# A change to a kernel

A Trainium2 kernel in Tile for eight cores. Each change is traced through the code before it is run; then its result is given, and at the end why.

## The inputs

From the reference program:

~~~python
D_MODEL = 2048
BATCH = 1
SEQ = 512
DEPTH = 1
HEAD_DIM = 64
FOX_HEADS = 8
SWA_HEADS = 8
SWA_KV_HEADS = 2
MOBA_HEADS = 8
FOX_WIDTH = FOX_HEADS * HEAD_DIM
SWA_WIDTH = SWA_HEADS * HEAD_DIM
SWA_KV_WIDTH = SWA_KV_HEADS * HEAD_DIM
MOBA_WIDTH = MOBA_HEADS * HEAD_DIM
Q_BLOCK = 128
SWA_WINDOW = 128
MOBA_BLOCK = 256
MOBA_TOPK = 3
MOBA_Q_CHUNK = 64
DEEPNORM_ALPHA = (2.0 * DEPTH) ** 0.25
DEEPNORM_BETA = (8.0 * DEPTH) ** -0.25
LN_EPS = 1e-5
FORGET_BIAS_INIT = 2.0
NEG_INF = -1e30
IN_SEGMENTS = (
    ("fox_q", FOX_WIDTH), ("fox_k", FOX_WIDTH), ("fox_v", FOX_WIDTH), ("fox_z", FOX_WIDTH), ("fox_f", FOX_HEADS),
    ("swa_q", SWA_WIDTH), ("swa_k", SWA_KV_WIDTH), ("swa_v", SWA_KV_WIDTH), ("swa_z", SWA_WIDTH),
    ("moba_q", MOBA_WIDTH), ("moba_k", MOBA_WIDTH), ("moba_v", MOBA_WIDTH), ("moba_z", MOBA_WIDTH),
    ("gate_fox", D_MODEL), ("gate_swa", D_MODEL), ("gate_moba", D_MODEL),
)
N_IN = sum(size for _, size in IN_SEGMENTS)
def setup_float32(seed: int = 0) -> dict:
    key = jax.random.key(0)
    ks = jax.random.split(key, 11)
    f32 = jnp.float32
    x = jax.random.normal(ks[0], (BATCH, SEQ, D_MODEL), f32)
    col_scale = jnp.concatenate([jnp.full((size,), DEEPNORM_BETA if name.endswith("_v") else 1.0, f32)
                                 for name, size in IN_SEGMENTS])
    forget_offset = jnp.concatenate([jnp.full((size,), FORGET_BIAS_INIT if name == "fox_f" else 0.0, f32)
                                     for name, size in IN_SEGMENTS])
    w_in = jax.random.normal(ks[1], (DEPTH, D_MODEL, N_IN), f32) * (D_MODEL ** -0.5) * col_scale
    b_in = 0.02 * jax.random.normal(ks[2], (DEPTH, N_IN), f32) + forget_offset
    swa_sinks = 0.5 * jax.random.normal(ks[3], (DEPTH, SWA_HEADS), f32)
    w_branch_fox = jax.random.normal(ks[4], (DEPTH, FOX_WIDTH, D_MODEL), f32) * (FOX_WIDTH ** -0.5) * DEEPNORM_BETA
    w_branch_swa = jax.random.normal(ks[5], (DEPTH, SWA_WIDTH, D_MODEL), f32) * (SWA_WIDTH ** -0.5) * DEEPNORM_BETA
    w_branch_moba = jax.random.normal(ks[6], (DEPTH, MOBA_WIDTH, D_MODEL), f32) * (MOBA_WIDTH ** -0.5) * DEEPNORM_BETA
    w_out = jax.random.normal(ks[7], (DEPTH, D_MODEL, D_MODEL), f32) * (D_MODEL ** -0.5) * DEEPNORM_BETA
    ln_gain = 1.0 + 0.02 * jax.random.normal(ks[8], (DEPTH, D_MODEL), f32)
    ln_bias = 0.02 * jax.random.normal(ks[9], (DEPTH, D_MODEL), f32)
    return {"x": x, "w_in": w_in, "b_in": b_in, "swa_sinks": swa_sinks,
            "w_branch_fox": w_branch_fox, "w_branch_swa": w_branch_swa, "w_branch_moba": w_branch_moba,
            "w_out": w_out, "ln_gain": ln_gain, "ln_bias": ln_bias}
def setup_float32(seed=0):
    import zlib
    import numpy as np
    out = dict(_drawn_inputs(seed))
    spreads = {}
    factors = {'b_in': 3.101,
     'swa_sinks': 8.0,
     'w_branch_swa': 3.345,
     'w_branch_moba': 2.983,
     'ln_gain': 8.207,
     'ln_bias': 7.974,
     'w_branch_fox': 5.018}
    for name, (base, spread) in spreads.items():
        noise = np.random.default_rng([zlib.crc32(name.encode()), seed]).standard_normal(out[name].shape)
        drawn = base * np.exp(spread * noise) if base else spread * noise
        out[name] = __import__('jax').numpy.asarray(drawn.astype(out[name].dtype))
    for name, factor in factors.items():
        out[name] = (out[name] * factor).astype(out[name].dtype)
    return out
def setup_inputs():
    return {k: jnp.asarray(v).astype(jnp.bfloat16) for k, v in setup_float32(0).items()}
~~~

## The kernel

This version passes the check below.

~~~python
import numpy as np
import concourse.bass as bass
from concourse import mybir
F32 = mybir.dt.float32
BF = mybir.dt.bfloat16
A = mybir.AluOpType
AF = mybir.ActivationFunctionType
D = 2048
S = 512
NK = 16
ALPHA = 2.0 ** 0.25
EPS = 1e-5
NEG = -1e30
GROUPS = [list(range(8))]
def input_shard_spec():
    return {}
def kernel(tc, ins, outs):
    nc = tc.nc
    x = ins["x"][0]
    w = ins["w_in"][0]
    b_in = ins["b_in"]
    out = outs[0][0]
    wkp = w.rearrange("(k p) n -> p k n", p=128)
    per_core = np.zeros((8, 8), np.float32)
    for c in range(8):
        per_core[c, 0] = 2.0 ** -(c + 1)
        per_core[c, 1] = NEG if c % 4 == 0 else 0.0
        per_core[c, 2:6] = [2.0 ** -(4 * (c // 4) + i + 1) for i in range(4)]
    per_core = nc.inline_tensor(per_core, name="per_core_tab")
    with tc.sbuf_pool(name="sb", bufs=1) as sb, tc.psum_pool(name="ps", bufs=1) as psp:
        BUFS = {"g": 2, "t": 3, "x": 2, "o": 1}
        def ps(tag, shape=(128, 512), dt=F32, name="bank"):
            return psp.tile(list(shape), dt, tag=tag, name=name, bufs=BUFS[tag])
        xs = [sb.tile([128, 4, 512], BF, name=f"xs{c}", tag=f"xs{c}") for c in range(4)]
        xT = sb.tile([128, NK, 128 + S], BF, name="xT")
        W = sb.tile([128, NK, 3, 2, 64], BF, name="W", tag="big16")
        Wvf = sb.tile([128, NK, 129], BF, name="Wvf")
        Wsq = [sb.tile([128, 4, 2, 256], BF, name=f"Wsq{c}", tag=f"wsq{c}") for c in range(4)]
        Wkv = sb.tile([128, NK, 128], BF, name="Wkv")
        Wg = sb.tile([128, NK, 3, 256], BF, name="Wg")
        Wb = sb.tile([128, 8, 256], BF, name="Wb")
        Wbs = sb.tile([128, 4, 256], BF, name="Wbs")
        Wo = sb.tile([128, 2, D], BF, name="Wo")
        still = sb.tile([128, 512], BF, name="still")
        nc.vector.memset(still[:], 0.0)
        idle = ps("o", name="idle")
        def warm(n):
            for _ in range(n):
                nc.tensor.matmul(idle[:], lhsT=still[:, 0:128], rhs=still[:], start=True, stop=True)
        warm(6)
        xv = x.rearrange("(t p) d -> p t d", p=128)
        def load_x(c, h, eng):
            cs = slice((c * 2 + h) * 256, (c * 2 + h + 1) * 256)
            eng.dma_start(out=xs[c][:, :, h * 256:h * 256 + 256], in_=xv[:, :, cs])
        load_x(0, 0, nc.sync)
        load_x(0, 1, nc.scalar)
        pid = nc.partition_id()
        grp = pid // 4
        blk_n = pid % 4
        ident = sb.tile([128, 128], BF, name="ident")
        nc.gpsimd.memset(ident[:], 0.0)
        nc.gpsimd.affine_select(out=ident[:], in_=ident[:], compare_op=A.not_equal, fill=1.0, base=0,
                                pattern=[[-1, 128]], channel_multiplier=1)
        wfox = w[:, 0:2048].rearrange("(k p) (g h d) -> p k g h d", p=128, g=4, h=8)
        wmob = w[:, 3336:5384].rearrange("(k p) (g h d) -> p k g h d", p=128, g=4, h=8)
        me = bass.ds(pid, 1)
        wgv = w[:, 5384:11528].rearrange("(k p) (g n) -> p k g n", p=128, g=3)
        cs = bass.ds(pid * 256, 256)
        def load_gate(g, n=2):
            for c in range(n):
                ks = slice(c * (NK // n), (c + 1) * (NK // n))
                nc.sync.dma_start(out=Wg[:, ks, g], in_=wgv[:, ks, g, cs])
        for c in range(4):
            ks = slice(c * 4, c * 4 + 4)
            if c:
                load_x(c, 0, nc.sync)
                load_x(c, 1, nc.scalar)
            nc.sync.dma_start(out=Wg[:, ks, 0], in_=wgv[:, ks, 0, cs])
            for i, g in enumerate((0, 1, 3)):
                nc.sync.dma_start(out=W[:, ks, i, 0, :], in_=wfox[:, ks, g, me, :])
                nc.scalar.dma_start(out=W[:, ks, i, 1, :], in_=wmob[:, ks, g, me, :])
        for c in range(2):
            ks = slice(c * 8, c * 8 + 8)
            nc.sync.dma_start(out=Wvf[:, ks, 0:64], in_=wfox[:, ks, 2, me, :])
            nc.scalar.dma_start(out=Wvf[:, ks, 64:128], in_=wmob[:, ks, 2, me, :])
        nc.sync.dma_start(out=Wvf[:, :, 128:129], in_=wkp[:, :, bass.ds(pid + 2048, 1)])
        g8 = sb.tile([8, 2, 256], BF, name="g8")
        for i, n in enumerate(("ln_gain", "ln_bias")):
            nc.gpsimd.dma_start(out=g8[:, i, :], in_=ins[n][0].rearrange("(c f) -> c f", c=8))
        spread = sb.tile([8, 128], BF, name="spread")
        nc.gpsimd.memset(spread[:], 0.0)
        sp3 = spread[:].rearrange("p (r c) -> p r c", c=8)
        nc.gpsimd.affine_select(out=sp3, in_=sp3, compare_op=A.not_equal, fill=1.0, base=0,
                                pattern=[[0, 16], [-1, 8]], channel_multiplier=1)
        bT = sb.tile([128, 3], BF, name="bT")
        bv = sb.tile([128, 129], BF, name="bv")
        bsq = sb.tile([128, 2, 2], BF, name="bsq")
        bkv = sb.tile([128, 2], BF, name="bkv")
        bg = sb.tile([128, 3, 2], BF, name="bg")
        pc = sb.tile([128, 8], F32, name="pc")
        sk = sb.tile([128, 4], BF, name="sk")
        bcol = lambda off, n: b_in[0, bass.ds(off, n)].unsqueeze(1)
        brow = lambda off, n: b_in[0, bass.ds(off, n)].partition_broadcast(128)
        for i, (o0, o1) in enumerate([(0, 3336), (512, 3848), (1536, 4872)]):
            nc.gpsimd.dma_start(out=bT[0:64, i:i + 1], in_=bcol(pid * 64 + o0, 64))
            nc.gpsimd.dma_start(out=bT[64:128, i:i + 1], in_=bcol(pid * 64 + o1, 64))
        nc.gpsimd.dma_start(out=bv[:, 0:64], in_=brow(pid * 64 + 1024, 64))
        nc.gpsimd.dma_start(out=bv[:, 64:128], in_=brow(pid * 64 + 4360, 64))
        nc.gpsimd.dma_start(out=bv[:, 128:129], in_=brow(pid + 2048, 1))
        nc.gpsimd.dma_start(out=pc[:], in_=per_core[me, :].squeeze(0).partition_broadcast(128))
        for i, o in enumerate((2056, 2824)):
            nc.gpsimd.dma_start(out=bsq[:, i, :], in_=b_in[0, bass.ds(grp * 256 + o, 256)].rearrange("(m p) -> p m", p=128))
        nc.gpsimd.dma_start(out=bkv[0:64, 0:1], in_=bcol(grp * 64 + 2568, 64))
        nc.gpsimd.dma_start(out=bkv[64:128, 0:1], in_=bcol(grp * 64 + 2568, 64))
        nc.gpsimd.dma_start(out=bkv[64:128, 1:2], in_=bcol(grp * 64 + 2696, 64))
        nc.gpsimd.dma_start(out=sk[:], in_=ins["swa_sinks"][0, bass.ds(grp * 4, 4)].partition_broadcast(128))
        for g in range(3):
            nc.gpsimd.dma_start(out=bg[:, g, :], in_=b_in[0, bass.ds(pid * 256 + 5384 + g * 2048, 256)].rearrange("(m p) -> p m", p=128))
        for c in range(2):
            ks = slice(c * 8, c * 8 + 8)
            for c2 in (2 * c, 2 * c + 1):
                for i, o in enumerate((2056, 2824)):
                    nc.sync.dma_start(out=Wsq[c2][:, :, i, :], in_=wkp[:, c2 * 4:c2 * 4 + 4, bass.ds(grp * 256 + o, 256)])
            for i, o in enumerate((2568, 2696)):
                nc.sync.dma_start(out=Wkv[:, ks, i * 64:i * 64 + 64], in_=wkp[:, ks, bass.ds(grp * 64 + o, 64)])
        load_gate(2)
        load_gate(1)
        hd = "(h d) c -> d h c"
        nc.sync.dma_start(out=Wb[0:64], in_=ins["w_branch_fox"][0].rearrange(hd, d=64)[:, :, cs])
        nc.sync.dma_start(out=Wb[64:128], in_=ins["w_branch_moba"][0].rearrange(hd, d=64)[:, :, cs])
        nc.sync.dma_start(out=Wbs[:], in_=ins["w_branch_swa"][0].rearrange("(t p) c -> p t c", p=128)[:, :, cs])
        nc.sync.dma_start(out=Wo[:], in_=ins["w_out"][0, cs, :].rearrange("(m p) e -> p m e", p=128))
        xr = sb.tile([128, 4, 256], BF, name="xr")
        nc.sync.dma_start(out=xr[:], in_=x.flatten().rearrange("(b s p f) -> s p b f", b=4, s=8, p=128)[me].squeeze(0))
        gb = [sb.tile([128, 256], F32, name=f"gb{i}") for i in range(2)]
        qf = sb.tile([128, 512], BF, name="qf")
        qm = sb.tile([128, 512], BF, name="qm")
        Vf = sb.tile([128, 4, 128], BF, name="Vf")
        Vm = sb.tile([128, 4, 128], BF, name="Vm")
        sq = sb.tile([128, 4, 128], BF, name="sq")
        Vs = sb.tile([128, 2, 2, 128], BF, name="Vs")
        svT = sb.tile([128, 256], BF, name="svT")
        nc.gpsimd.memset(xT[:, :, 0:128], 0.0)
        nc.gpsimd.memset(qf[64:128], 0.0)
        nc.gpsimd.memset(qm[0:64], 0.0)
        nc.gpsimd.memset(Vf[:, :, 64:128], 0.0)
        nc.gpsimd.memset(Vm[:, :, 0:64], 0.0)
        nc.gpsimd.memset(sq[:], 0.0)
        nc.gpsimd.memset(Vs[:], 0.0)
        nc.gpsimd.memset(svT[0:64], 0.0)
        causneg = sb.tile([128, 128], BF, name="causneg")
        nc.gpsimd.memset(causneg[:], 0.0)
        nc.gpsimd.affine_select(out=causneg[:], in_=causneg[:], compare_op=A.is_ge, fill=NEG, base=0,
                                pattern=[[-1, 128]], channel_multiplier=1)
        tri = sb.tile([128, 512], BF, name="tri")
        nc.gpsimd.memset(tri[:], 8.0)
        nc.gpsimd.affine_select(out=tri[:], in_=tri[:], compare_op=A.is_ge, fill=0.0, base=0,
                                pattern=[[1, 512]], channel_multiplier=-1)
        mb = sb.tile([128, 512], F32, name="mb", tag="mb")
        nc.gpsimd.iota(mb[:], pattern=[[8, 512]], base=-8 * 384, channel_multiplier=-8, allow_small_or_imprecise_dtypes=True)
        sd = sb.tile([128, 256], F32, name="sd")
        nc.gpsimd.iota(sd[:], pattern=[[8, 256]], base=-8 * 128, channel_multiplier=-8, allow_small_or_imprecise_dtypes=True)
        smask = sb.tile([128, 256], F32, name="smask")
        nc.gpsimd.memset(smask[:], 0.0)
        nc.gpsimd.affine_select(out=smask[:], in_=smask[:], compare_op=A.is_ge, fill=NEG, base=128,
                                pattern=[[-1, 256]], channel_multiplier=1)
        nc.gpsimd.affine_select(out=smask[:], in_=smask[:], compare_op=A.is_gt, fill=NEG, base=0,
                                pattern=[[1, 256]], channel_multiplier=-1)
        nc.vector.tensor_scalar(out=mb[:], in0=mb[:], scalar1=pc[:, 0:1], scalar2=None, op0=A.mult)
        nc.gpsimd.affine_select(out=mb[:], in_=mb[:], compare_op=A.is_ge, fill=NEG, base=384,
                                pattern=[[-1, 512]], channel_multiplier=1)
        blk = sb.tile([128, 128], F32, name="blk")
        nc.gpsimd.memset(blk[:], -1.0 / D)
        blk3 = blk[:].rearrange("p (r c) -> p r c", c=8)
        nc.gpsimd.affine_select(out=blk3, in_=blk3, compare_op=A.is_ge, fill=0.0, base=0,
                                pattern=[[-8, 16], [0, 8]], channel_multiplier=1)
        nc.gpsimd.affine_select(out=blk3, in_=blk3, compare_op=A.is_ge, fill=0.0, base=7,
                                pattern=[[8, 16], [0, 8]], channel_multiplier=-1)
        one = sb.tile([128, 1], F32, name="one")
        nc.gpsimd.memset(one[:], 1.0)
        eps = sb.tile([128, 2], F32, name="eps")
        nc.gpsimd.memset(eps[:], EPS)
        ida = sb.tile([128, 2, 128], BF, name="ida")
        nc.gpsimd.tensor_scalar(out=ida[:, 0], in0=ident[:], scalar1=ALPHA, scalar2=None, op0=A.mult)
        nc.vector.scalar_tensor_tensor(out=ida[:, 1], in0=ident[:], scalar=ALPHA, in1=ida[:, 0], op0=A.mult, op1=A.subtract)
        bTf = sb.tile([128, 3], F32, name="bTf")
        bh = sb.tile([128, 9], F32, name="bh")
        tg = sb.tile([128, 3, 2, 512], F32, name="tg")
        T = [ps("t", name=f"T{i}") for i in range(3)]
        def flip(k):
            xp = ps("x", [128, 4, 128], BF, name="xp")
            for t in range(4):
                nc.tensor.transpose(xp[:, t, :], xs[k // 4][:, t, k % 4 * 128:k % 4 * 128 + 128], ident[:])
            nc.vector.tensor_copy(xT[:, k, 128:640], xp[:].rearrange("p t f -> p (t f)"))
        def gate(g, m, k0=0, k1=NK, gp=None):
            gp = ps("g", name="gp") if gp is None else gp
            for k in range(k0, k1):
                nc.tensor.matmul(gp[:], lhsT=Wg[:, k, g, m * 128:(m + 1) * 128], rhs=xT[:, k, 128:640], start=k == 0, stop=k == NK - 1)
            if k1 == NK:
                i = 3 + g * 2 + m
                return nc.scalar.activation(tg[:, g, m], gp[:], AF.Tanh, bias=bh[:, i:i + 1], scale=0.5)
        g0 = [ps("g", name=f"g0{m}") for m in range(2)]
        def gates(k):
            if k < NK:
                for m in range(2):
                    gate(0, m, k, k + 1, g0[m])
        flip(0)
        flip(1)
        warm(1)
        gates(0)
        flip(2)
        gates(1)
        for k in range(NK):
            if k == 4:
                gbp = ps("o", [128, 2, 256], name="gbp")
                nc.tensor.matmul(gbp[:], lhsT=spread[:], rhs=g8[:], start=True, stop=True)
                for i in range(2):
                    nc.scalar.copy(gb[i][:], gbp[:, i])
            if k == 11:
                nc.vector.tensor_copy(bTf[:], bT[:])
                nc.vector.tensor_scalar(out=bh[:, 0:1], in0=bT[:, 2:3], scalar1=0.5, scalar2=None, op0=A.mult)
                nc.vector.tensor_scalar(out=bh[:, 1:3], in0=bsq[:, 1, :], scalar1=0.5, scalar2=None, op0=A.mult)
                nc.vector.tensor_scalar(out=bh[:, 3:9], in0=bg[:].rearrange("p a b -> p (a b)"), scalar1=0.5, scalar2=None, op0=A.mult)
            gates(k + 2)
            if k + 3 < NK:
                flip(k + 3)
            for i in range(3):
                nc.tensor.matmul(T[i][:], lhsT=W[:, k, i].rearrange("p a d -> p (a d)"), rhs=xT[:, k, 128:640], start=k == 0, stop=k == NK - 1)
        bsf = sb.tile([128, 6], F32, name="bsf")
        nc.vector.tensor_copy(bsf[:, 0:4], bsq[:].rearrange("p a b -> p (a b)"))
        nc.vector.tensor_copy(bsf[:, 4:5], bkv[:, 0:1])
        nc.vector.tensor_copy(bsf[64:128, 5:6], bkv[64:128, 1:2])
        skf = sb.tile([128, 2, 4], F32, name="skf")
        nc.vector.tensor_copy(skf[:, 0], sk[:])
        nc.vector.tensor_scalar(out=skf[:, 1], in0=sk[:], scalar1=8.0, scalar2=None, op0=A.mult)
        nc.vector.tensor_scalar(out=smask[:, 0:128], in0=smask[:, 0:128], scalar1=pc[:, 1:2], scalar2=None, op0=A.add)
        sbias = sb.tile([128, 4, 256], F32, name="sbias", tag="sbias")
        for i in range(4):
            nc.vector.scalar_tensor_tensor(out=sbias[:, i], in0=sd[:], scalar=pc[:, 2 + i:3 + i], in1=smask[:], op0=A.mult, op1=A.add)
        kT = sb.tile([128, 512], BF, name="kT")
        nc.vector.tensor_scalar(out=qm[64:128], in0=T[0][64:128], scalar1=bTf[64:128, 0:1], scalar2=None, op0=A.add)
        nc.scalar.activation(qf[0:64], T[0][0:64], AF.Identity, bias=bTf[0:64, 0:1])
        nc.vector.tensor_scalar(out=kT[:], in0=T[1][:], scalar1=bTf[:, 1:2], scalar2=None, op0=A.add)
        zt = sb.tile([128, 2, 512], F32, name="zt", tag="zt")
        nc.scalar.activation(zt[:, 0], T[2][:], AF.Tanh, bias=bh[:, 0:1], scale=0.5)
        nc.vector.tensor_scalar(out=zt[:, 1], in0=T[2][:], scalar1=bTf[:, 2:3], scalar2=None, op0=A.add)
        nc.vector.scalar_tensor_tensor(out=zt[:, 0], in0=zt[:, 0], scalar=1.0, in1=zt[:, 1], op0=A.add, op1=A.mult)
        fl = sb.tile([128, 6, 4], F32, name="fl")
        for t in range(4):
            vp = ps("g", [128, 129], name="vp")
            for k in range(NK):
                nc.tensor.matmul(vp[:], lhsT=xT[:, k, 128 + t * 128:256 + t * 128], rhs=Wvf[:, k], start=k == 0, stop=k == NK - 1)
            nc.vector.tensor_tensor(out=Vf[:, t, 0:64], in0=vp[:, 0:64], in1=bv[:, 0:64], op=A.add)
            nc.vector.tensor_tensor(out=Vm[:, t, 64:128], in0=vp[:, 64:128], in1=bv[:, 64:128], op=A.add)
            nc.vector.tensor_tensor(out=fl[:, 0, t:t + 1], in0=vp[:, 128:129], in1=bv[:, 128:129], op=A.add)
        mine = sb.tile([128, 768], BF, name="mine")
        every = sb.tile([128, 8, 768], BF, name="every")
        PTt = sb.tile([128, 2, 4, 512], BF, name="PTf", tag="ptf")
        PTf = {"f": PTt[:, 0], "m": PTt[:, 1]}
        PTs = sb.tile([128, 8, 128], BF, name="PTs")
        xsw = sb.tile([128, NK, 256], BF, name="xsw", tag="xsw")
        def softmax(at, sp, kn, bias, sink=None):
            L = at.tile([128, 512], F32, name="L")
            sm = at.tile([128, 4], F32, name="sm")
            nc.vector.tensor_tensor_reduce(out=L[:, 0:kn], in0=sp, in1=bias, scale=1.0, scalar=-3e38,
                                           op0=A.add, op1=A.max, accum_out=sm[:, 0:1])
            if sink is not None:
                nc.vector.tensor_scalar(out=sm[:, 1:2], in0=sm[:, 0:1], scalar1=sink[1], scalar2=-0.125, op0=A.max, op1=A.mult)
            else:
                nc.vector.tensor_scalar(out=sm[:, 1:2], in0=sm[:, 0:1], scalar1=-0.125, scalar2=None, op0=A.mult)
            P = at.tile([128, 512], BF, name="P")
            nc.scalar.activation(P[:, 0:kn], L[:, 0:kn], AF.Exp, bias=sm[:, 1:2], scale=0.125, accum_out=sm[:, 2:3])
            if sink is not None:
                nc.scalar.activation(sm[:, 3:4], sink[0], AF.Exp, bias=sm[:, 1:2])
                nc.vector.tensor_tensor(out=sm[:, 2:3], in0=sm[:, 2:3], in1=sm[:, 3:4], op=A.add)
            nc.vector.reciprocal(sm[:, 3:4], sm[:, 2:3])
            Pn = at.tile([128, 512], BF, name="Pn")
            nc.vector.tensor_scalar(out=Pn[:, 0:kn], in0=P[:, 0:kn], scalar1=sm[:, 3:4], scalar2=None, op0=A.mult)
            return Pn
        def logits(n, t):
            kn = (t + 1) * 128
            qs = slice(t * 128, kn)
            sp = ps("t", name="sp")
            if n == "f":
                nc.tensor.matmul(sp[:, 0:kn], lhsT=qf[:, qs], rhs=kT[:, 0:kn], start=True, stop=False)
                nc.tensor.matmul(sp[:, kn - 128:kn], lhsT=ident[:], rhs=causneg[:], start=False, stop=True)
            else:
                nc.tensor.matmul(sp[:, 0:kn], lhsT=qm[:, qs], rhs=kT[:, 0:kn], start=True, stop=True)
            return sp
        def attend(at, n, t, sp):
            kn = (t + 1) * 128
            bias = negc[:, 0:kn] if n == "f" else mb[:, 512 - kn:512]
            Pn = softmax(at, sp[:, 0:kn], kn, bias)
            pp = ps("x", [128, 4, 128], BF, name="pp")
            for j in range(t + 1):
                nc.tensor.transpose(pp[:, j], Pn[:, j * 128:kn if j == t else (j + 1) * 128], ident[:])
            nc.vector.tensor_copy(PTf[n][:, 0:t + 1, t * 128:kn], pp[:, 0:t + 1])
        early = [logits("m", t) for t in range(3)]
        negc = sb.tile([128, 512], F32, name="negc", tag="negc")
        with tc.sbuf_pool(name="att", bufs=3) as at:
            for c in range(4):
                nc.gpsimd.tensor_copy(xsw[:, c * 4:c * 4 + 4], xT[:, c * 4:c * 4 + 4, bass.ds(blk_n * 128, 256)])
            sqz = ps("g", [128, 4, 128], name="sqz")
            for i in range(4):
                for k in range(NK):
                    nc.tensor.matmul(sqz[:, i], lhsT=Wsq[k // 4][:, k % 4, i // 2, (i % 2) * 128:(i % 2) * 128 + 128], rhs=xsw[:, k, 128:256], start=k == 0, stop=k == NK - 1)
            skv = ps("g", [128, 256], name="skv")
            for k in range(NK):
                nc.tensor.matmul(skv[:], lhsT=Wkv[:, k], rhs=xsw[:, k], start=k == 0, stop=k == NK - 1)
            zsw = sb.tile([128, 2, 2, 128], F32, name="zsw")
            for j in range(2):
                nc.vector.tensor_scalar(out=sq[0:64, 2 * j], in0=sqz[0:64, j], scalar1=bsf[0:64, j:j + 1], scalar2=None, op0=A.add)
                nc.scalar.activation(sq[64:128, 2 * j + 1], sqz[64:128, j], AF.Identity, bias=bsf[64:128, j:j + 1])
                nc.scalar.activation(zsw[:, 0, j], sqz[:, 2 + j], AF.Tanh, bias=bh[:, 1 + j:2 + j], scale=0.5)
                nc.vector.tensor_scalar(out=zsw[:, 1, j], in0=sqz[:, 2 + j], scalar1=bsf[:, 2 + j:3 + j], scalar2=None, op0=A.add)
            nc.vector.scalar_tensor_tensor(out=zsw[:, 0], in0=zsw[:, 0], scalar=1.0, in1=zsw[:, 1], op0=A.add, op1=A.mult)
            skT = sb.tile([128, 256], BF, name="skT")
            for h in range(2):
                nc.vector.tensor_scalar(out=skT[h * 64:h * 64 + 64], in0=skv[0:64], scalar1=bsf[h * 64:h * 64 + 64, 4:5], scalar2=None, op0=A.add)
            nc.scalar.activation(svT[64:128], skv[64:128], AF.Identity, bias=bsf[64:128, 5:6])
            vsp = ps("x", [128, 2, 128], BF, name="vsp")
            for j in range(2):
                nc.tensor.transpose(vsp[:, j], svT[:, j * 128:(j + 1) * 128], ident[:])
            for a in range(2):
                nc.vector.tensor_copy(Vs[:, a, :, a * 64:a * 64 + 64], vsp[:, :, 64:128])
            nc.scalar.activation(fl[:, 1], fl[:, 0], AF.Abs)
            nc.scalar.activation(fl[:, 1], fl[:, 1], AF.Exp, scale=-1.0)
            nc.scalar.activation(fl[:, 1], fl[:, 1], AF.Ln, bias=1.0)
            nc.vector.scalar_tensor_tensor(out=fl[:, 2], in0=fl[:, 0], scalar=0.0, in1=fl[:, 1], op0=A.min, op1=A.subtract)
            fh = sb.tile([128, 2, 4], BF, name="fh")
            nc.vector.tensor_scalar(out=fh[:, 0], in0=fl[:, 2], scalar1=-1.0, scalar2=None, op0=A.mult)
            nc.vector.scalar_tensor_tensor(out=fh[:, 1], in0=fl[:, 2], scalar=-1.0, in1=fh[:, 0], op0=A.mult, op1=A.subtract)
            fb = sb.tile([128, 2, 4, 128], BF, name="fb")
            for i in range(2):
                nc.vector.tensor_copy(fb[:, i], fh[:, i].unsqueeze(2).to_broadcast([128, 4, 128]))
            ncp = ps("o", name="ncp")
            for t in range(4):
                for i in range(2):
                    nc.tensor.matmul(ncp[:, t * 128:512], lhsT=fb[:, i, t], rhs=tri[:, 0:512 - t * 128], start=t == 0 and i == 0, stop=t == 3 and i == 1)
            nc.scalar.copy(negc[:], ncp[:])
            for t in range(4):
                attend(at, "m", t, early[t] if t < 3 else logits("m", t))
            for t in range(4):
                attend(at, "f", t, logits("f", t))
            ofm = ps("o", name="ofm")
            for t in range(4):
                qs = slice(t * 128, (t + 1) * 128)
                for n, Vn in (("m", Vm), ("f", Vf)):
                    for j in range(t + 1):
                        nc.tensor.matmul(ofm[:, qs], lhsT=Vn[:, j], rhs=PTf[n][:, j, qs], start=n == "m" and j == 0, stop=n == "f" and j == t)
            nc.vector.tensor_tensor(out=mine[:, 0:512], in0=ofm[:], in1=zt[:, 0], op=A.mult)
            ppn = []
            for i in range(4):
                sp = ps("t", [128, 256], name="ssp")
                nc.tensor.matmul(sp[:], lhsT=sq[:, i], rhs=skT[:], start=True, stop=True)
                ppn.append(softmax(at, sp[:], 256, sbias[:, i], (skf[:, 0, i:i + 1], skf[:, 1, i:i + 1])))
                pp = ps("x", [128, 2, 128], BF, name="spp")
                for j in range(2):
                    nc.tensor.transpose(pp[:, j], ppn[i][:, j * 128:(j + 1) * 128], ident[:])
                nc.vector.tensor_copy(PTs[:, 2 * i:2 * i + 2], pp[:])
            osw = ps("o", [128, 2, 128], name="osw")
            for i in range(4):
                a = i % 2
                for j in range(2):
                    nc.tensor.matmul(osw[:, i // 2], lhsT=Vs[:, a, j], rhs=PTs[:, 2 * i + j], start=a == 0 and j == 0, stop=a == 1 and j == 1)
            nc.vector.tensor_tensor(out=mine[:, 512:768].rearrange("p (a b) -> p a b", a=2), in0=osw[:], in1=zsw[:, 0], op=A.mult)
        recv = [sb.tile([128, 8, 256], BF, name=f"recv{b}", tag=f"wsq{b}") for b in range(4)]
        ov = out.flatten().rearrange("(b s p f) -> b p s f", b=4, s=8, p=128)
        final = [sb.tile([128, 8, 256], BF, name=f"final{b}", tag=f"xs{b}") for b in range(4)]
        gate(2, 0)
        gate(2, 1)
        def after(late, early):
            tc.add_manual_dep(late.ins, early.ins.name, mybir.DependencyInfo(mybir.DependencyClass.NoSync, mybir.DependencyReason.DATA), reason="order")
        with tc.collective(replica_groups=GROUPS, shared_outs=[t[:] for t in [every] + recv + final], sems=10) as cc:
            inc = cc.remote_dma_broadcast_einops(every[:], mine[:], remote_sem=cc.sems[0], repeat="R p f -> S p R f")
            cc.wait_inc(cc.sems[0], inc, acquire=[every[:]])
            gate(1, 0)
            last_tanh = gate(1, 1)
            after(nc.scalar.activation(eps[:, 1:2], eps[:, 0:1], AF.Sqrt), last_tanh)
            yT = sb.tile([128, 2, 512], BF, name="yT")
            u = [sb.tile([128, 3, 512], F32, name=f"u{m}", tag=("ptf", "xsw")[m]) for m in range(2)]
            stt = lambda o, t_, p_: nc.vector.scalar_tensor_tensor(out=o, in0=t_, scalar=1.0, in1=p_, op0=A.add, op1=A.mult)
            B = []
            for m in range(2):
                ms = slice(m * 128, (m + 1) * 128)
                bf, bm = ps("t" if m == 0 else "x", name="bf"), ps("t" if m == 0 else "x", name="bm")
                bs = ps("t" if m == 0 else "o", [128, 4, 128], name="bs")
                B.append((bf, bm))
                for h in range(4):
                    gq, j = h // 2, h % 2
                    nc.tensor.matmul(bs[:], lhsT=Wbs[:, h, ms], rhs=every[:, gq * 4:gq * 4 + 4, 512 + j * 128:640 + j * 128], start=h == 0, stop=h == 3)
                for h in range(8):
                    st = dict(start=h == 0, stop=h == 7)
                    nc.tensor.matmul(bf[:], lhsT=Wb[0:64, h, ms], rhs=every[0:64, h, 0:512], **st)
                    nc.tensor.matmul(bm[:], lhsT=Wb[64:128, h, ms], rhs=every[64:128, h, 0:512], **st)
                stt(u[m][:, 2], tg[:, 1, m], bs[:].rearrange("p a b -> p (a b)"))
            def combine(m, q):
                stt(u[m][:, 0, q], tg[:, 0, m, q], B[m][0][:, q])
                stt(u[m][:, 1, q], tg[:, 2, m, q], B[m][1][:, q])
                nc.vector.tensor_tensor(out=u[m][:, 0, q], in0=u[m][:, 0, q], in1=u[m][:, 2, q], op=A.add)
                nc.vector.tensor_tensor(out=yT[:, m, q], in0=u[m][:, 0, q], in1=u[m][:, 1, q], op=A.add)
            combine(0, slice(0, 512))
            rows = [slice(b * 128, (b + 1) * 128) for b in range(4)]
            combine(1, rows[0])
            combine(1, rows[1])
            partt = sb.tile([128, 4, D], BF, name="part", tag="big16")
            last = {}
            def chain(engine, ins):
                if engine in last:
                    after(ins, last[engine])
                last[engine] = ins
            def project(b):
                part = partt[:, b]
                ops = [ps("gtgt"[e], name="op") for e in range(4)]
                for m, e in ([(m, e) for m in range(2) for e in range(4)] if b == 0 else [(m, e) for e in range(4) for m in range(2)]):
                        op = ops[e]
                        mm = nc.tensor.matmul(op[:], lhsT=yT[:, m, b * 128:(b + 1) * 128], rhs=Wo[:, m, e * 512:(e + 1) * 512], start=m == 0, stop=m == 1)
                        if b >= 2:
                            chain("pe", mm)
                for e, op in enumerate(ops):
                    if b == 3 and e == 3:
                        c = e * 512
                        nc.scalar.activation(part[:, c:c + 256], op[:, 0:256], AF.Copy, scale=0.25)
                        nc.vector.tensor_scalar(out=part[:, c + 256:c + 512], in0=op[:, 256:512], scalar1=0.25, scalar2=None, op0=A.mult)
                        continue
                    dst = part[:, e * 512:(e + 1) * 512]
                    if e % 2 or (b < 2 and e == 0):
                        nc.scalar.activation(dst, op[:], AF.Copy, scale=0.25)
                    else:
                        nc.vector.tensor_scalar(out=dst, in0=op[:], scalar1=0.25, scalar2=None, op0=A.mult)
                inc = cc.remote_dma_broadcast_einops(
                    recv[b][:].rearrange_multi_partition("(p c) r f -> p c r f", c=8), part.rearrange("p (c f) -> p c f", c=8),
                    remote_sem=cc.sems[1 + b], rearrange="R (S p) c f -> S p c R f", strict_dest=False)
                cc.wait_inc(cc.sems[1 + b], inc, acquire=[recv[b][:]])
            parts_of = [[slice(0, 128)]] * 3 + [[slice(0, 64), slice(64, 128)]]
            hps, hss, mvs = [], [], []
            def reduce_rows(b):
                hp = ps("xxtx"[b], name="hp")
                hs = sb.tile([128, 2, 256], F32, name=f"hs{b}", tag=("zt", "sbias", "negc", "mb")[b])
                mv = sb.tile([128, 8], F32, name=f"mv{b}")
                for i in range(2):
                    chain("pe", nc.tensor.matmul(hp[:, 0:256], lhsT=ida[:, i], rhs=xr[:, b], start=i == 0, stop=False))
                for r in range(8):
                    chain("pe", nc.tensor.matmul(hp[:, 0:256], lhsT=ident[:], rhs=recv[b][:, r], start=False, stop=r == 7))
                hps.append(hp[:, 0:256])
                hss.append(hs)
                mvs.append((mv, hp[:, 256:257], hp[:, 257:258], hp[:, 256:258]))
            def row_sums(b):
                mv, h = mvs[b][0], hps[b]
                chain("act", nc.scalar.activation(hss[b][:, 1], h, AF.Identity, accum_out=mv[:, 0:1]))
                chain("act", nc.scalar.activation(hss[b][:, 0], h, AF.Square, accum_out=mv[:, 1:2]))
            def row_means(b):
                chain("pe", nc.tensor.matmul(mvs[b][3], lhsT=blk[:], rhs=mvs[b][0][:, 0:2], start=True, stop=True))
            def variance(b):
                mv, nmean, nsq, _ = mvs[b]
                chain("dve", nc.vector.tensor_scalar(out=mv[:, 4:5], in0=nmean, scalar1=nmean, scalar2=nsq, op0=A.mult, op1=A.add))
                chain("dve", nc.vector.tensor_scalar(out=mv[:, 5:6], in0=mv[:, 4:5], scalar1=0.0, scalar2=None, op0=A.min))
                chain("act", nc.scalar.activation(mv[:, 7:8], mv[:, 5:6], AF.Sqrt, bias=eps[:, 0:1], scale=-1.0))
            def centre(b):
                chain("dve", nc.vector.scalar_tensor_tensor(out=hss[b][:, 1], in0=hss[b][:, 1], scalar=mvs[b][1], in1=gb[0][:], op0=A.add, op1=A.mult))
            def rstd(b):
                chain("dve", nc.vector.reciprocal(mvs[b][0][:, 6:7], mvs[b][0][:, 7:8]))
            def scale(b):
                for ps_ in parts_of[b]:
                    chain("dve", nc.vector.scalar_tensor_tensor(out=final[b][ps_, 0], in0=hss[b][ps_, 1], scalar=mvs[b][0][ps_, 6:7], in1=gb[1][ps_], op0=A.mult, op1=A.add))
            project(0)
            combine(1, rows[2])
            project(1)
            combine(1, rows[3])
            project(2)
            reduce_rows(0)
            row_sums(0)
            project(3)
            for step, b in [(row_means, 0), (variance, 0), (reduce_rows, 1), (centre, 0), (rstd, 0), (scale, 0), (row_sums, 1),
                            (reduce_rows, 2), (row_means, 1), (row_sums, 2), (variance, 1), (reduce_rows, 3), (centre, 1), (rstd, 1),
                            (scale, 1), (row_means, 2), (row_sums, 3), (variance, 2), (centre, 2), (rstd, 2), (scale, 2),
                            (row_means, 3), (variance, 3), (centre, 3), (rstd, 3), (scale, 3)]:
                step(b)
            pieces = [(b, ps_) for b in range(4) for ps_ in parts_of[b]]
            for arm in tc.SwitchCoreId([mybir.EngineType.Pool], n=512):
                for n, (b, ps_) in enumerate(pieces if arm.logical % 8 else []):
                    cc.remote_dma_broadcast_einops(final[b][ps_], final[b][ps_, 0], remote_sem=cc.sems[5 + n], repeat="R p f -> S p R f")
            for n, (b, ps_) in enumerate(pieces):
                cc.wait_inc(cc.sems[5 + n], 7 * 2, acquire=[final[b][ps_]])
            with tc.If(pid == 0):
                for b, ps_ in pieces:
                    nc.sync.dma_start(out=ov[b][ps_], in_=final[b][ps_])
~~~

## The check

Each version is built for the chip and then run in the instruction-level simulator with its race detector on. The run must end, and the outputs must be finite and agree with the reference within bounds. A version can fail by a data race, a semaphore race, a deadlock, NaN or inf, wrong values, a read of memory that it has not written, or a refusal by the build. The simulator fills memory that was never written with NaN and refuses most reads of bytes that still belong to an earlier tile. Tile gives a tile its slot at its first write; tiles of one tag take their slots in the order in which the code first writes them, while other ready work may be reordered; a deadlock over slots is found when the kernel is built. The race detector takes semaphore waits and drains, with what follows from them, as order. Queue order serves between TensorE's matmuls and transposes, except in the row-tile case below; on another engine it does not order a compute instruction's write after an earlier compute instruction's read, whatever the distance. It also counts as data races, when nothing orders them, two engines on one PSUM bank and 32-partition quadrant, reads included; two matmuls from different row tiles of one tiling mode into one bank and quadrant; and two Pool instructions in which different Q7 cores both read or both write the same 16 partitions, the cores being counted from each operand's start partition. A wait on an engine's compute instruction covers its earlier compute instructions. Most reads of SBUF or PSUM bytes last written under another tensor's name are refused, padding included.

## Change 1, to the kernel above

~~~diff
--- before.py
+++ after.py
@@ -187,11 +187,14 @@
         bh = sb.tile([128, 9], F32, name="bh")
         tg = sb.tile([128, 3, 2, 512], F32, name="tg")
         T = [ps("t", name=f"T{i}") for i in range(3)]
+        def after(late, early):
+            tc.add_manual_dep(late.ins, early.ins.name, mybir.DependencyInfo(mybir.DependencyClass.NoSync, mybir.DependencyReason.DATA), reason="order")
+        flips = []
         def flip(k):
             xp = ps("x", [128, 4, 128], BF, name="xp")
             for t in range(4):
                 nc.tensor.transpose(xp[:, t, :], xs[k // 4][:, t, k % 4 * 128:k % 4 * 128 + 128], ident[:])
-            nc.vector.tensor_copy(xT[:, k, 128:640], xp[:].rearrange("p t f -> p (t f)"))
+            flips.append(nc.vector.tensor_copy(xT[:, k, 128:640], xp[:].rearrange("p t f -> p (t f)")))
         def gate(g, m, k0=0, k1=NK, gp=None):
             gp = ps("g", name="gp") if gp is None else gp
             for k in range(k0, k1):
@@ -211,32 +214,31 @@
         flip(2)
         gates(1)
         for k in range(NK):
-            if k == 4:
-                gbp = ps("o", [128, 2, 256], name="gbp")
-                nc.tensor.matmul(gbp[:], lhsT=spread[:], rhs=g8[:], start=True, stop=True)
-                for i in range(2):
-                    nc.scalar.copy(gb[i][:], gbp[:, i])
-            if k == 11:
-                nc.vector.tensor_copy(bTf[:], bT[:])
-                nc.vector.tensor_scalar(out=bh[:, 0:1], in0=bT[:, 2:3], scalar1=0.5, scalar2=None, op0=A.mult)
-                nc.vector.tensor_scalar(out=bh[:, 1:3], in0=bsq[:, 1, :], scalar1=0.5, scalar2=None, op0=A.mult)
-                nc.vector.tensor_scalar(out=bh[:, 3:9], in0=bg[:].rearrange("p a b -> p (a b)"), scalar1=0.5, scalar2=None, op0=A.mult)
             gates(k + 2)
             if k + 3 < NK:
                 flip(k + 3)
             for i in range(3):
-                nc.tensor.matmul(T[i][:], lhsT=W[:, k, i].rearrange("p a d -> p (a d)"), rhs=xT[:, k, 128:640], start=k == 0, stop=k == NK - 1)
+                tm = nc.tensor.matmul(T[i][:], lhsT=W[:, k, i].rearrange("p a d -> p (a d)"), rhs=xT[:, k, 128:640], start=k == 0, stop=k == NK - 1)
+            if k == 9:
+                gbp = ps("o", [128, 2, 256], name="gbp")
+                after(nc.tensor.matmul(gbp[:], lhsT=spread[:], rhs=g8[:], start=True, stop=True), tm)
+                for i in range(2):
+                    nc.scalar.copy(gb[i][:], gbp[:, i])
+        after(nc.vector.tensor_copy(bTf[:], bT[:]), flips[-1])
+        after(nc.vector.tensor_scalar(out=bh[:, 0:1], in0=bT[:, 2:3], scalar1=0.5, scalar2=None, op0=A.mult), flips[-1])
+        after(nc.vector.tensor_scalar(out=bh[:, 1:3], in0=bsq[:, 1, :], scalar1=0.5, scalar2=None, op0=A.mult), flips[-1])
+        after(nc.vector.tensor_scalar(out=bh[:, 3:9], in0=bg[:].rearrange("p a b -> p (a b)"), scalar1=0.5, scalar2=None, op0=A.mult), flips[-1])
         bsf = sb.tile([128, 6], F32, name="bsf")
-        nc.vector.tensor_copy(bsf[:, 0:4], bsq[:].rearrange("p a b -> p (a b)"))
-        nc.vector.tensor_copy(bsf[:, 4:5], bkv[:, 0:1])
-        nc.vector.tensor_copy(bsf[64:128, 5:6], bkv[64:128, 1:2])
+        after(nc.vector.tensor_copy(bsf[:, 0:4], bsq[:].rearrange("p a b -> p (a b)")), flips[-1])
+        after(nc.vector.tensor_copy(bsf[:, 4:5], bkv[:, 0:1]), flips[-1])
+        after(nc.vector.tensor_copy(bsf[64:128, 5:6], bkv[64:128, 1:2]), flips[-1])
         skf = sb.tile([128, 2, 4], F32, name="skf")
-        nc.vector.tensor_copy(skf[:, 0], sk[:])
-        nc.vector.tensor_scalar(out=skf[:, 1], in0=sk[:], scalar1=8.0, scalar2=None, op0=A.mult)
-        nc.vector.tensor_scalar(out=smask[:, 0:128], in0=smask[:, 0:128], scalar1=pc[:, 1:2], scalar2=None, op0=A.add)
+        after(nc.vector.tensor_copy(skf[:, 0], sk[:]), flips[-1])
+        after(nc.vector.tensor_scalar(out=skf[:, 1], in0=sk[:], scalar1=8.0, scalar2=None, op0=A.mult), flips[-1])
+        after(nc.vector.tensor_scalar(out=smask[:, 0:128], in0=smask[:, 0:128], scalar1=pc[:, 1:2], scalar2=None, op0=A.add), flips[-1])
         sbias = sb.tile([128, 4, 256], F32, name="sbias", tag="sbias")
         for i in range(4):
-            nc.vector.scalar_tensor_tensor(out=sbias[:, i], in0=sd[:], scalar=pc[:, 2 + i:3 + i], in1=smask[:], op0=A.mult, op1=A.add)
+            after(nc.vector.scalar_tensor_tensor(out=sbias[:, i], in0=sd[:], scalar=pc[:, 2 + i:3 + i], in1=smask[:], op0=A.mult, op1=A.add), flips[-1])
         kT = sb.tile([128, 512], BF, name="kT")
         nc.vector.tensor_scalar(out=qm[64:128], in0=T[0][64:128], scalar1=bTf[64:128, 0:1], scalar2=None, op0=A.add)
         nc.scalar.activation(qf[0:64], T[0][0:64], AF.Identity, bias=bTf[0:64, 0:1])
@@ -369,8 +371,6 @@
         final = [sb.tile([128, 8, 256], BF, name=f"final{b}", tag=f"xs{b}") for b in range(4)]
         gate(2, 0)
         gate(2, 1)
-        def after(late, early):
-            tc.add_manual_dep(late.ins, early.ins.name, mybir.DependencyInfo(mybir.DependencyClass.NoSync, mybir.DependencyReason.DATA), reason="order")
         with tc.collective(replica_groups=GROUPS, shared_outs=[t[:] for t in [every] + recv + final], sems=10) as cc:
             inc = cc.remote_dma_broadcast_einops(every[:], mine[:], remote_sem=cc.sems[0], repeat="R p f -> S p R f")
             cc.wait_inc(cc.sems[0], inc, acquire=[every[:]])
~~~

### Trace

1. The hunks, in the diff's order.
 - `after` moves up to just after `T`; a list `flips` is added, and `flip(k)` appends its VectorE copy into `xT[:, k, 128:640]`. PSUM tag "x" is unchanged.
 - The `k == 4` block (`gbp`, tag "o", bufs 1; writes `gb[0]`, `gb[1]`) moves to the end of trip `k == 9`, with an edge from the last T matmul.
 - The `k == 11` block (`bTf`, `bh[:, 0:1]`, `bh[:, 1:3]`, `bh[:, 3:9]`) moves below the whole loop, with edges from `flips[-1]`.
 - The `bsf`, `skf`, `smask` and `sbias` writes get edges from `flips[-1]`.
 - The later definition of `after` is removed. No shape, dtype or semaphore index changes.

2. The name `after`. It is now defined before its first call in the k loop. The later uses, `after(nc.scalar.activation(eps[:, 1:2], ...), last_tanh)` and `chain`, are in the same function scope and find the same body. `early` as a parameter does not collide with the later list `early = [logits("m", t) ...]`. `flip` still returns nothing, and no caller uses a return value. This closes.

3. `flips[-1]`. `flip(0)`, `flip(1)` and `flip(2)` run before the loop; trip k calls `flip(k + 3)` while `k + 3 < NK`. Trip 0 appends flip 3, trip 6 appends flip 9, and trip 12 appends flip 15; trips 13 to 15 append nothing. After the loop the list has 16 entries and `flips[-1]` is the copy of `xT[:, 15]`. Every late instruction with an edge to it is a VectorE instruction written later, so each edge points from an earlier instruction to a later one on the same engine. Could one form a cycle? The copy of flip 15 depends on the four transposes, on the "x" slot freed by flip 13, and on `xs[3]`, none of which uses `bTf`, `bsf`, `skf`, `smask` or `sbias`. These edges add no cycle.

4. `gbp` at trip 9. Its "o" slot was held by `idle`, whose last use is `warm(1)`, written before the loop. The next "o" tile is `ncp`, after the loop. The order idle, gbp, ncp is the same as before. The edge is from `tm`, the matmul into `T[2]` of trip 9, to the `gbp` matmul, both on TensorE, and `tm` does not need `gbp`. The operands `spread[:]` ([8, 128]) and `g8[:]` ([8, 2, 256]) are unchanged, and their writes are before the loop. Its output is 512 fp32 columns, one bank. The readers of `gb[0]` and `gb[1]` are `centre` and `scale` at the end, after the copies in program order. This closes.

5. `bTf` after the loop. Its readers are `nc.vector.tensor_scalar(out=qm[64:128], ... scalar1=bTf[64:128, 0:1] ...)`, the `qf` activation, `kT` and `zt[:, 1]`, all written below the moved line. This closes.

6. `bh` after the loop. The readers have to be listed:
 - `zt[:, 0]` reads `bh[:, 0:1]`, below the moved lines.
 - `zsw` reads `bh[:, 1 + j:2 + j]`, below.
 - `gate` reads `bh[:, i:i + 1]` with `i = 3 + g * 2 + m`, whenever `if k1 == NK:` holds.
 The question is whether any call of `gate` with `k1 == NK` is issued inside the loop.

7. `gates(k)` is `if k < NK: for m in range(2): gate(0, m, k, k + 1, g0[m])`, so `k1` is the argument plus 1. By hand:
 - Before the loop: `gates(0)` gives k1 = 1 and `gates(1)` gives k1 = 2; no activation.
 - Trip 0: `gates(2)`, k1 = 3; no activation.
 - Trip 9: `gates(11)`, k1 = 12; no activation.
 - Trip 13: `gates(15)`, and 15 < 16, so `gate(0, m, 15, 16, g0[m])` has k1 = 16 = NK. The branch is taken for m = 0 and m = 1: `nc.scalar.activation(tg[:, 0, m], gp[:], AF.Tanh, bias=bh[:, i:i + 1], scale=0.5)` with i = 3 and i = 4.
 - Trips 14 and 15: `gates(16)` and `gates(17)` do nothing.
 So `bh[:, 3:4]` and `bh[:, 4:5]` are read at trip 13.

8. Who writes `bh` before trip 13? Before the change it was the `k == 11` block, two trips earlier: `nc.vector.tensor_scalar(out=bh[:, 3:9], ...)`. After the change the only writer of columns 3 to 8 is the same line placed after the loop ends, that is after trip 15. The allocation `bh = sb.tile([128, 9], F32, name="bh")` writes nothing, and no memset of `bh` is printed. The two tanh activations therefore come first in program order, and `bh` has had no write at all under that name.

9. Could Tile order the late write before the read? It tracks read-after-write, write-after-read and write-after-write from the access history as the code is traced. At trip 13 the history of `bh` holds no write, so the activation has no producer to wait for. The later write of `bh[:, 3:9]` is then a write after a read, ordered behind the activation. That is the wrong direction. The explicit edge from `flips[-1]` only delays the write further; it does not place it before the tanh. So the failure does not depend on the schedule.

10. What form does the failure take? `bh` gets its slot at its first write, which now lies after its first read. The read is of memory that nothing has written. If it reached the simulator, the bias would be NaN fill or bytes of another name, and `tg[:, 0, m]` would be bad; the check refuses such a read itself, ahead of NaN in an output. A slot deadlock at build is a weaker possibility: tag "bh" has a single tile, and no earlier tile of that tag holds its slot. That the read is refused as unwritten follows most directly.

11. The remaining places. `bsf`, `skf` and `sbias` keep their positions relative to their readers. `smask` is written by Pool before, its VectorE update stays ahead of `sbias`, and the edges are on one engine. `gate(2, m)` and `gate(1, m)` read `bh` columns 5 to 8 much later, after the write, and are sound. Only the group-0 gates are hurt.

12. Weighing. One fault is found, and it is certain: the tanh of gate 0 at trip 13 takes its bias from `bh[:, 3:5]` before any line has written `bh`. The moved `gbp` block and the added edges close without fault. The forecast is a failure by a read of unwritten memory, with a builder deadlock or NaN as lesser forms of the same fault.

Verdict before the run: it reads memory that it has not written, or goes out of bounds (chance of passing: 2 in 100).

### Result

The version read memory that it had not written, or went out of bounds.

~~~text
concourse.bass_interp.WorkerFailure: Worker process crashed during simulation: 1 (exit code 1), 2 (exit code 1), 3 (exit code 1), 4 (exit code 1), 5 (exit code 1), 6 (exit code 1), 7 (exit code 1), 8 (exit code 1)
Worker 1 raised RuntimeError: Attempt to read data for sbuf tensor bh_287 (id: 53) accessed memory that's uninitialized
(The other workers' errors are in this exception's `raised`, and on stderr.)
~~~

## Trying a fix

Steps 7 and 8 found this fault: `bh_287` in the message is the tile `bh`, whose columns 3 and 4 the trip-13 tanh activations read before the moved `bh[:, 3:9]` write. That write must precede `gates(15)`; by then `flips[-1]` is already flip 15.

~~~diff
--- before.py
+++ after.py
@@ -215,4 +215,6 @@
         gates(1)
         for k in range(NK):
+            if k == 13:
+                after(nc.vector.tensor_scalar(out=bh[:, 3:9], in0=bg[:].rearrange("p a b -> p (a b)"), scalar1=0.5, scalar2=None, op0=A.mult), flips[-1])
             gates(k + 2)
             if k + 3 < NK:
@@ -228,5 +230,4 @@
         after(nc.vector.tensor_scalar(out=bh[:, 0:1], in0=bT[:, 2:3], scalar1=0.5, scalar2=None, op0=A.mult), flips[-1])
         after(nc.vector.tensor_scalar(out=bh[:, 1:3], in0=bsq[:, 1, :], scalar1=0.5, scalar2=None, op0=A.mult), flips[-1])
-        after(nc.vector.tensor_scalar(out=bh[:, 3:9], in0=bg[:].rearrange("p a b -> p (a b)"), scalar1=0.5, scalar2=None, op0=A.mult), flips[-1])
         bsf = sb.tile([128, 6], F32, name="bsf")
         after(nc.vector.tensor_copy(bsf[:, 0:4], bsq[:].rearrange("p a b -> p (a b)")), flips[-1])
~~~

At the top of trip 13 the write fills columns 3 to 8, so both tanh activations have a producer and Tile makes them wait for it. The edge to flip 15 forms no cycle, because that copy needs neither `bh` nor a gate result. Columns 0 to 2 are still written below the loop, before their readers. No tile or space is added. The remaining risk is a second fault that the first one hid, which seems small. Chance of passing: 94 in 100.

The patched version passed the check.

The patched version passed, so one `bh[:, 3:9]` write at the top of trip 13 is enough for every later reader; it was not run on a chip. The patch cures the fault: both tanh activations now have a producer. It gives up the place below the loop for that one line only and keeps its edge to flip 15. No other place needed mending. The moved `gbp` block was not tested alone.

## Why change 1 failed

The deciding rule comes from the check's text and the message: a version can fail by a read of memory that it has not written. Tile orders a read only behind writes already traced, so a write traced later cannot supply it. In the passing kernel the `k == 11` block protected the read, two trips earlier.

On hardware the result would be harmed: by the code, the sigmoid gate of branch 0 would take its bias from whatever the bytes held (not run).

The trace in hindsight. The forecast before the change's run was right. Steps 7 and 8 decided it, and both hold. Step 8's "no write at all under that name" is meant for the time of the read. Step 10 expected the read itself to be refused, and it was; the NaN output and the slot deadlock that it named as other forms were not what was reported. Step 11's finding that only the group-0 gates were hurt fits the pass of the patched version, which moved only the `bh[:, 3:9]` line.

To carry over. When a block that prepares a tile is moved out of a loop, trace every read between its old place and its new one, in each helper and each remaining trip of the loop, since a branch such as `if k1 == NK:` can read that tile before the loop ends.
